# A change to a kernel

A Trainium2 kernel in raw Bass. Each change is traced through the code before it is run; then its result is given, and at the end why.

## The inputs

From the reference program:

~~~python
D_MODEL = 1024
BATCH = 1
SEQ = 256
DEPTH = 2
MLA_HEADS = 8
MLA_NOPE = 64
MLA_ROPE = 32
MLA_V = 64
Q_LORA = 384
KV_LORA = 256
DSA_HEADS = 8
DSA_HEAD_DIM = 64
IDX_HEADS = 8
IDX_DIM = 32
TOPK_MAX = 256
D_FF = 2816
N_EXPERTS = 8
TOP_K = 2
D_FF_EXPERT = 3584
ROPE_THETA = 10000.0
Q_BLOCK = 128
NORM_EPS = 1e-5
MAX_POS_OFFSET = 1024
ALPHA = (2 * DEPTH) ** 0.25
BETA = (8 * DEPTH) ** -0.25
N_DENSE = (DEPTH + 1) // 2
N_MOE = DEPTH // 2
IN_SIZES = (
    Q_LORA,
    KV_LORA,
    MLA_ROPE,
    DSA_HEADS * DSA_HEAD_DIM,
    DSA_HEADS * DSA_HEAD_DIM,
    DSA_HEADS * DSA_HEAD_DIM,
    IDX_HEADS * IDX_DIM,
    IDX_DIM,
    IDX_HEADS,
    2 * D_MODEL,
)
D_IN = sum(IN_SIZES)
kernel_name = "hybrid_mla_dsa_deepnorm_moe"
_drawn_inputs = setup_inputs
def setup_inputs(seed: int = 0) -> dict:
    key = jax.random.key(seed)
    ks = jax.random.split(key, 24)
    def nrm(k, shape, fan_in, s=1.0):
        return jax.random.normal(k, shape, jnp.float32) * (s * fan_in ** -0.5)
    def gain(k, shape):
        return 1.0 + 0.01 * jax.random.normal(k, shape, jnp.float32)
    x = jax.random.normal(ks[0], (BATCH, SEQ, D_MODEL), jnp.float32)
    offset = jax.random.randint(ks[1], (BATCH, 1), 0, MAX_POS_OFFSET, dtype=jnp.int32)
    positions = offset + jnp.arange(SEQ, dtype=jnp.int32)[None, :]
    return {
        "x": x,
        "positions": positions,
        "w_in": nrm(ks[2], (DEPTH, D_MODEL, D_IN), D_MODEL),
        "mla_q_norm": gain(ks[3], (DEPTH, Q_LORA)),
        "w_uq": nrm(ks[4], (DEPTH, Q_LORA, MLA_HEADS * (MLA_NOPE + MLA_ROPE)), Q_LORA),
        "mla_kv_norm": gain(ks[5], (DEPTH, KV_LORA)),
        "w_ukv": nrm(ks[6], (DEPTH, KV_LORA, MLA_HEADS * (MLA_NOPE + MLA_V)), KV_LORA),
        "w_o_mla": nrm(ks[7], (DEPTH, MLA_HEADS * MLA_V, D_MODEL), MLA_HEADS * MLA_V, BETA),
        "w_o_dsa": nrm(ks[8], (DEPTH, DSA_HEADS * DSA_HEAD_DIM, D_MODEL), DSA_HEADS * DSA_HEAD_DIM, BETA),
        "w_out": nrm(ks[9], (DEPTH, D_MODEL, D_MODEL), D_MODEL, BETA),
        "ln1_g": gain(ks[10], (DEPTH, D_MODEL)),
        "ln1_b": 0.01 * jax.random.normal(ks[11], (DEPTH, D_MODEL), jnp.float32),
        "ln2_g": gain(ks[12], (DEPTH, D_MODEL)),
        "ln2_b": 0.01 * jax.random.normal(ks[13], (DEPTH, D_MODEL), jnp.float32),
        "dense_w1": nrm(ks[14], (N_DENSE, D_MODEL, D_FF), D_MODEL),
        "dense_w3": nrm(ks[15], (N_DENSE, D_MODEL, D_FF), D_MODEL),
        "dense_w2": nrm(ks[16], (N_DENSE, D_FF, D_MODEL), D_FF, BETA),
        "moe_router": nrm(ks[17], (N_MOE, D_MODEL, N_EXPERTS), D_MODEL),
        "moe_w1": nrm(ks[18], (N_MOE, N_EXPERTS, D_MODEL, D_FF_EXPERT), D_MODEL),
        "moe_w3": nrm(ks[19], (N_MOE, N_EXPERTS, D_MODEL, D_FF_EXPERT), D_MODEL),
        "moe_w2": nrm(ks[20], (N_MOE, N_EXPERTS, D_FF_EXPERT, D_MODEL), D_FF_EXPERT, BETA),
    }
def setup_inputs(seed=0):
    import zlib
    import numpy as np
    out = dict(_drawn_inputs(seed))
    spreads = {}
    factors = {'mla_q_norm': 8.0, 'mla_kv_norm': 8.0, 'ln1_g': 2.971, 'ln2_g': 2.952, 'ln2_b': 3.467}
    for name, (base, spread) in spreads.items():
        noise = np.random.default_rng([zlib.crc32(name.encode()), seed]).standard_normal(out[name].shape)
        drawn = base * np.exp(spread * noise) if base else spread * noise
        out[name] = __import__('jax').numpy.asarray(drawn.astype(out[name].dtype))
    for name, factor in factors.items():
        out[name] = (out[name] * factor).astype(out[name].dtype)
    return out
~~~

## The kernel

This version passes the check below. Parts that the changes do not touch are left out, as marked.

~~~python
from contextlib import ExitStack
import concourse.bass as bass
from concourse import mybir
ALU = mybir.AluOpType
ACT = mybir.ActivationFunctionType
F32 = mybir.dt.float32
F32R = mybir.dt.float32r
I32 = mybir.dt.int32
AX_X = mybir.AxisListType.X
P = 128
D = 1024
SEQ = 256
T = SEQ // P
DEPTH = 2
KD = D // P
# ... lines 16 to 23 left out
EXPERTS = 8
D_FFE = 3584
EPS = 1e-5
ALPHA = (2 * DEPTH) ** 0.25
# ... lines 28 to 40 left out
W = 512
# ... lines 42 to 45 left out
CAP = P
MASKED = -1e30
TAKEN = -3e38
# ... lines 49 to 51 left out
UNUSED = 3e38
# ... lines 53 to 58 left out
NF = RQ + RD
UNIT = 4 * W
RAW = 7
SPLIT = 3
HEAD, REST = 0, 1
DG = len(DENSE)
# ... lines 65 to 77 left out
STREAM = mixer_units(0) + ffn_units(DG) + mixer_units(1)
JOB = ffn_units(NG)
FIRST = len(STREAM)
# ... lines 81 to 90 left out
def build(nc, a, out):
    ctx = ExitStack()
    with ctx:
        def sb(name, shape, dt=F32):
            return ctx.enter_context(nc.sbuf_tensor(name, shape, dt))
        def sem(name):
            return ctx.enter_context(nc.semaphore(name))
# ... lines 98 to 109 left out
        split = fixed("split", [P, SPLIT, 2, UNIT], F32R)
        x = fixed("x", [P, T, D])
        r_xT = region(2 * KD * SEQ * 4)
        xT = put("xT", [P, 2, KD, SEQ], r_xT, F32R)
# ... lines 114 to 116 left out
        r_att = region((2 * 5 * SEQ + 2 * W) * 4)
        cT = put("cT", [P, 2, 5, SEQ], r_att, F32R)
        ropeA = put("ropeA", [P, W], r_att + 2 * 5 * SEQ * 4)
        ropeB = put("ropeB", [P, W], r_att + (2 * 5 * SEQ + W) * 4)
# ... lines 121 to 147 left out
        o_tok = [[proj[:, t, C_DQ + m * W:C_DQ + (m + 1) * W] for t in range(T)] for m in range(2)]
        silu = put("silu", [P, T, W], r_proj)
        hid = put("hid", [P, T, W], r_proj + 4096)
        hT = put("hT", [P, 2, 4, SEQ], r_proj + 8192, F32R)
        xeT = put("xeT", [P, 2, KD, CAP], r_proj + 16384, F32R)
        y = put("y", [P, T, D], r_proj + 24576)
        oe = put("oe", [P, D], r_dT)
        pick = put("pick", [P, T, CAP], r_km)
        comb_at = put("comb_at", [P, T, CAP], r_km + 1024)
        combT = put("combT", [P, SEQ], r_km + 2048)
        slot_no = put("slot_no", [P, 2 * CAP], r_km + 3072)
        before = put("before", [P, P], r_km + 4096)
        ones = put("ones", [P, P], r_km + 4608)
        wr = put("wr", [P, KD * EXPERTS], r_km + 5120)
        wrs = put("wrs", [P, 2, KD * EXPERTS], r_km + 5376, F32R)
# ... lines 163 to 169 stand in the diff
        rope32 = fixed("rope32", [P, T, 2, ROPE])
        rope64 = fixed("rope64", [P, T, 2, DH])
        gcol = fixed("gcol", [P, DEPTH, 5])
        expo = fixed("expo", [P, 1])
        stat = fixed("stat", [P, T, 2, 6])
# ... lines 175 to 181 left out
        flags = fixed("flags", [1, 64])
        jobs = fixed("jobs", [1, 32], I32)
        assert where[0] <= nc.sbuf_usable_end
        bank = [ctx.enter_context(nc.psum_tensor(f"bank{i}", [P, W], F32)) for i in range(8)]
        landed = [sem(f"landed{i}") for i in range(RAW)]
        heads_made, rests_made = sem("unit_heads_made"), sem("unit_rests_made")
        x_in, small_in, router_in, lnp_in, out_done = (sem(n) for n in ("x_in", "small_in", "router_in", "lnp_in", "out_done"))
        half_mm, w2_tile, ya_mm, w1_half, w3_half = (sem(n) for n in ("first_halves_mm", "w2_first_tile_mm", "mla_branch_mm", "w1_first_half_mm", "w3_first_half_mm"))
        c_rest, o_rest, m_rest, x_rest, h_rest, gat_rest, wr_ready = (
            sem(n) for n in ("latents_rest", "heads_rest", "merged_rest", "x_rest", "hidden_rest", "gathered_rest", "router_split"))
        consts = sem("consts_ready")
        sin_in, trig_done, tables = sem("sin_in_ready"), sem("trig_done"), sem("rope_tables_ready")
        proj_mm, proj_ev = sem("proj_mm"), sem("proj_evacuated")
        idx_roped, dsa_roped, kr_roped, qm_roped = (sem(n) for n in ("idx_roped", "dsa_roped", "kr_roped", "qm_roped"))
        idx_tr, idx_ev, dots_mm, relu_ev, scored, selected = (
            sem(n) for n in ("idx_turned", "idx_evacuated", "dots_mm", "relu_ready", "head_scored", "keys_selected"))
        sq_done, ms_ready, rms_ready, lat_norm, c_tr, c_ev = (
            sem(n) for n in ("squares_summed", "mean_square_ready", "rms_ready", "latents_normed", "latents_turned", "latents_evacuated"))
        uq_mm, uq_ev, ukv_mm, ukv_ev, kr_put = (sem(n) for n in ("uq_mm", "uq_evacuated", "ukv_mm", "ukv_evacuated", "key_rope_placed"))
        dsa_tr, dsa_ev, mq_tr, mq_ev, mk_tr, mk_ev = (
            sem(n) for n in ("dsa_turned", "dsa_evacuated", "mla_q_turned", "mla_q_evacuated", "mla_k_turned", "mla_k_evacuated"))
        qk_mm, row_max, probs, p_tr, p_ev, pv_mm, o_ev = (
            sem(n) for n in ("qk_mm", "row_max_ready", "probs_ready", "probs_turned", "probs_evacuated", "pv_mm", "heads_normed"))
        o_tr, oT_ev, y_mm, merged, m_tr, m_ev, out_mm = (
            sem(n) for n in ("heads_turned", "heads_evacuated", "branches_mm", "merged", "merged_turned", "merged_evacuated", "out_mm"))
# ... lines 207 to 214 stand in the diff
        pool_passed = sem("pool_passed_wait")
        dve_step, act_step, pool_step = sem("dve_step"), sem("act_step"), sem("pool_step")
        def number(unit):
            return STREAM.index(unit)
        def used_up(unit):
            kind = unit[0]
            if kind in ("w1", "w3"):
                full, half = (w1_mm, w1_half) if kind == "w1" else (w3_mm, w3_half)
                return (full, T * (unit[1] + 1)) if unit[2] else (half, unit[1] + 1)
            if kind == "w2":
                return w2_mm, 2 * unit[1] + unit[2] + 1
            l = unit[1]
            if kind == "in":
                return (proj_mm, T * NCH * l + T * (unit[2] + 1)) if unit[3] else (half_mm, HALVES * l + unit[2] + 1)
            if kind == "out":
                return (out_mm, 4 * l + 2 * (unit[2] + 1)) if unit[3] else (half_mm, HALVES * l + NCH + unit[2] + 1)
            if kind == "uq":
                return uq_mm, 4 * l + 2 * (unit[2] + 1)
            if kind == "ukv":
                return ukv_mm, 4 * (l + 1)
            return (ya_mm, 2 * l + unit[2] + 1) if kind == "oa" else (y_mm, 4 * l + 2 * (unit[2] + 1))
# ... lines 236 to 245 left out
        def source(unit):
            kind = unit[0]
            if kind == "in":
                c, n = CHUNKS[unit[2]]
                return by_k(a["w_in"][unit[1]], c, n, 4 * unit[3], 4), 4, n
            if kind == "out":
                return by_k(a["w_out"][unit[1]], unit[2] * W, W, 4 * unit[3], 4), 4, W
            if kind == "uq":
                return by_k(a["w_uq"][unit[1]], unit[2] * 384, 384, 0, 3), 3, 384
            if kind == "ukv":
                return by_k(a["w_ukv"][unit[1]], 0, 2 * W, 0, 2), 2, 2 * W
            if kind in ("oa", "ob"):
                return by_k(a[{"oa": "w_o_mla", "ob": "w_o_dsa"}[kind]][unit[1]], unit[2] * W, W, 0, 4), 4, W
            c, n = DENSE[unit[1]]
# ... lines 260 to 286 stand in the diff
            n = FIRST + m
            dve.wait_ge(heads_made, PER_JOB * j + (n + 1))
            dve.tensor_tensor(split[:, n % SPLIT, REST, :], raw[:, n % RAW, :],
# ... lines 290 to 295 stand in the diff
                    crowded = eng.value_load(jobs[0:1, bass.ds(e, 1)], min_val=0, max_val=1)
                    with eng.If(crowded > 0):
                        rank = eng.value_load(jobs[0:1, bass.ds(e + EXPERTS, 1)], min_val=0, max_val=4)
                        body(rank + EXPERTS, e)
            return many
        def all_jobs(eng, job):
            job(0, True)
            with eng.Fori(1, EXPERTS) as e:
                job(e, False)
            return crowded_experts(eng, lambda j, e: job(j, False))
        @block.sync
        def _(sp):
            sp.dma_start(x[:, :, :], a["x"][0].rearrange("(t p) d -> p t d", p=P)).then_inc(x_in, 16)
            for n, unit in enumerate(STREAM):
                if n >= RAW:
                    sp.wait_ge(rests_made, n - RAW + 1)
                src, k, cols = source(unit)
                sp.dma_start(as_weights(raw[:, n % RAW, :], k, cols), src).then_inc(landed[n % RAW], 16)
            def expert_stream(j, e):
                for m, (kind, g, half) in enumerate(JOB):
                    n = FIRST + m
                    w = a["moe_" + kind][0][e]
                    src = by_k(w, half * W, W, 4 * g, 4) if kind == "w2" else by_k(w, g * W, W, 4 * half, 4)
                    sp.wait_ge(rests_made, PER_JOB * j + (n - RAW + 1))
# ... lines 320 to 326 stand in the diff
                sp.dma_start(out[0, t * P:(t + 1) * P, :], x[:, t, :]).then_inc(out_done, 16)
            sp.wait_ge(out_done, T * 16)
        def slot_constants(pool):
            pool.wait_ge(merged, 4 * DEPTH)
            pool.memset(r_list[:, :, EXPERTS:16], UNUSED).then_inc(slot_ids, 1)
            pool.memset(ones[:, :], 1.0).then_inc(slot_ids, 1)
            pool.wait_ge(slot_ids, 2)
            pool.affine_select(out=before[:, :], in_=ones[:, :], compare_op=ALU.is_gt, fill=0.0,
                               base=0, pattern=[[1, P]], channel_multiplier=-1).then_inc(slot_ids, 1)
            pool.iota(slot_no[:, :], pattern=[[1, 2 * CAP]], base=0, channel_multiplier=0,
# ... lines 337 to 343 stand in the diff
                pool.tensor_copy(cur[:, 0:2], r_pos[:, :, bass.ds(e, 1)].rearrange("p t n -> p (t n)"))
                pool.tensor_copy(cur[:, 2:4], r_comb[:, :, bass.ds(e, 1)].rearrange("p t n -> p (t n)")).then_inc(cur_put, 1)
                pool.wait_ge(cur_put, j + 1)
                pool.wait_ge(gat_mm, 2 * j + CREDIT)
                pool.sem_inc(pool_passed, 1)
# ... lines 349 to 353 left out
                for t in range(T):
                    ins = pool.tensor_tensor(comb_at[:, t, :], pick[:, t, :], cur[:, 2 + t:3 + t].to_broadcast([P, CAP]), ALU.mult)
                ins.then_inc(comb_put, 1)
            pool.sem_inc(comb_put, CREDIT)
            with pool.Fori(0, EXPERTS) as e:
# ... lines 359 to 361 left out
        def _(pool):
            n = [0]
            def step(ins):
                n[0] += 1
                ins.then_inc(pool_step, 1)
                pool.wait_ge(pool_step, n[0])
# ... lines 368 to 375 left out
            pool.sem_inc(consts, 1)
            for l in range(DEPTH):
                for t in range(T):
                    k = T * l + t + 1
                    pool.wait_ge(ms_ready, k)
                    pool.tensor_tensor(rms[:, t, 2:4], rms[:, t, 0:2], expo[:, :].to_broadcast([P, 2]), ALU.pow).then_inc(rms_ready, 1)
# ... lines 382 to 400 left out
        def slots_of(g):
            return slice(g % 2 * CAP, (g % 2 + 1) * CAP)
        def act_dense(act):
# ... lines 404 to 416 left out
            for m, (kind, g, half) in enumerate(ffn_units(DG)):
# ... lines 418 to 423 left out
                make_head(act, MIXER + m + SPLIT)
        def router_weights(act):
            act.wait_ge(slot_ids, 4)
            act.dma_start(wr[:, :].rearrange("p (k e) -> p k e", k=KD), a["moe_router"][0].rearrange("(k p) e -> p k e", p=P)).then_inc(router_in, 16)
            act.wait_ge(router_in, 16)
            act.copy(wrs[:, HEAD, :], wr[:, :]).then_inc(wr_ready, 1)
        def act_experts(act):
            act.wait_ge(chosen, 1)
            act.activation(r_exp, r_exp, ACT.Exp).then_inc(exp_done, 1)
            def expert_out(j, h):
                act.wait_ge(w2_mm, 2 * NG * j + (2 * (DG + NG) - 1 + h))
                act.wait_ge(sc_mm, 4 * j + CREDIT)
                act.copy(oe[:, h * W:(h + 1) * W], bank[4 + h][:, :]).then_inc(oe_ev, 1)
            def job(j, is_first):
# ... lines 438 to 451 stand in the diff
                        act.wait_ge(w1_mm, NG * j + (T * DG + g + 1))
                        act.wait_ge(hid_ev, NG * j + (T * DG + max(g - 1, 0)))
                        act.activation(silu[:, g % 2, :], bank[2 * (g % 2)][:, :], ACT.Silu).then_inc(silu_ev, 1)
                    if m + SPLIT < PER_JOB:
                        job_head(act, j, m + SPLIT)
# ... lines 457 to 464 left out
            act.sem_inc(comb_ev, CREDIT)
            act.sem_inc(oe_ev, CREDIT)
            extra = all_jobs(act, job)
            for h in range(2):
                expert_out(extra + (EXPERTS - 1), h)
        @block.scalar
        def _(act):
# ... lines 472 to 481 left out
                        act.copy(xT[:, HEAD, 4 * h:4 * h + 4, t * P:(t + 1) * P], blocks(bank[n], 4)).then_inc(x_ev, 1)
            make_head(act, 0)
            turned_x(0)
            for n in range(1, SPLIT):
                make_head(act, n)
# ... lines 487 to 494 stand in the diff
                        k = T * c + t
                        act.wait_ge(proj_mm, T * NCH * l + k + 1)
                        src, dst = bank[k % 4], proj[:, t, c0:c0 + n]
                        raw_cols = max(0, min(n, C_GA - c0))
                        if raw_cols == n:
# ... lines 500 to 519 left out
                def relus(heads):
                    for h in heads:
# ... lines 522 to 525 left out
                        act.activation(relu[:, h % 4, :], bank[4 + h % 4][:, 0:384], ACT.Relu,
                                       scale=float(IDX_HEADS * IDX_DIM) ** -0.5).then_inc(relu_ev, 1)
# ... lines 528 to 536 left out
                for m in range(2 * NCH):
                    head(m + SPLIT)
# ... lines 539 to 553 left out
                for h in range(2):
                    head(2 * NCH + h + SPLIT)
# ... lines 556 to 558 left out
                head(2 * NCH + 2 + SPLIT)
# ... lines 560 to 568 left out
                def exps(u):
                    k = 16 * l + u
                    scale = float(QK if u < 8 else DH) ** -0.5
# ... lines 572 to 595 left out
                for m in range(21, 29):
                    head(m + SPLIT)
# ... lines 598 to 612 left out
        def rest_of(dve, dst, src, done):
            return dve.tensor_tensor(dst[REST], src, dst[HEAD].bitcast(F32), ALU.subtract).then_inc(done, 1)
        def dve_dense(dve, step, layer_norm, first_half_stats, add_residual):
            def hidden(g):
                n = DENSE[g][1]
                for t in range(T):
# ... lines 619 to 623 left out
                    dve.tensor_tensor(hid[:, t, 0:n], silu[:, t, 0:n], bank[1 + 2 * t][:, 0:n], ALU.mult).then_inc(hid_ev, 1)
# ... lines 625 to 629 left out
            for m, (kind, g, half) in enumerate(ffn_units(DG)):
# ... lines 631 to 638 left out
                    first_half_stats(lambda t: add_residual(t, 0, 4 + 2 * t))
                if m < PER_DENSE - 1:
                    make_rest(dve, MIXER + m + SPLIT)
            def second_half(t):
                dve.wait_ge(*((w2_mm, 2 * DG) if t else (w2_tile, 2 * DG)))
                add_residual(t, 1, 5 + 2 * t)
# ... lines 645 to 700 stand in the diff
                    dve.wait_ge(w3_mm, NG * j + k)
                    dve.wait_ge(h_tr, NG * j + (k - (2 if g else 1)))
                    dve.tensor_tensor(hid[:, g % 2, :], silu[:, g % 2, :], bank[1 + 2 * (g % 2)][:, :], ALU.mult).then_inc(hid_ev, 1)
                def turned(g):
                    dve.wait_ge(h_ev, NG * j + (T * DG + g + 1))
                    rest_of(dve, [hT[:, i, :, slots_of(g)] for i in (HEAD, REST)], blocks(bank[6], 4), h_rest)
                for m, (kind, g, half) in enumerate(JOB):
                    if (kind, half) == ("w3", 1):
                        hidden(g)
                    if m + SPLIT < PER_JOB:
                        job_rest(dve, j, m + SPLIT)
# ... lines 712 to 715 left out
            dve.sem_inc(y_add, CREDIT)
            extra = all_jobs(dve, job)
            add_up(extra + (EXPERTS - 1))
            dve.wait_ge(y_add, 4 * extra + (4 * EXPERTS + CREDIT))
        @block.vector
        def _(dve):
            n = [0]
            def step(ins):
                n[0] += 1
                ins.then_inc(dve_step, 1)
                dve.wait_ge(dve_step, n[0])
            def angles():
# ... lines 728 to 730 left out
                for t in range(T):
                    for h in range(2):
                        ins = dve.tensor_scalar(trig[:, t, h * NF:(h + 1) * NF], invf[:, :], posf[:, t:t + 1], None, ALU.mult)
                step(ins)
                for h in range(2):
                    cols = slice(h * NF, (h + 1) * NF)
                    step(dve.tensor_scalar(turns[:, :, cols], trig[:, :, cols], 1.0 / TWO_PI, 0.25 * h, ALU.mult, ALU.add))
                step(dve.tensor_scalar(turns[:, :, :], turns[:, :, :], ROUND, None, ALU.add))
                step(dve.tensor_scalar(turns[:, :, :], turns[:, :, :], ROUND, None, ALU.subtract))
                for part in (hi, mid, lo):
                    step(dve.scalar_tensor_tensor(out=trig[:, :, :], in0=turns[:, :, :], scalar=-part, in1=trig[:, :, :],
                                                  op0=ALU.mult, op1=ALU.add))
                step(dve.tensor_scalar(trig[:, :, NF:2 * NF], trig[:, :, NF:2 * NF], HALF_PI, None, ALU.add))
                dve.tensor_scalar(trig[:, :, :], trig[:, :, :], PI_F, -PI_F, ALU.min, ALU.max).then_inc(sin_in, 1)
            def rope_tables():
                dve.wait_ge(trig_done, 1)
                for tab, f0, nf in ((rope32, 0, RQ), (rope64, RQ, RD)):
# ... lines 748 to 750 left out
                    dve.tensor_scalar(tab[:, :, 1, 0:nf], s_, -1.0, None, ALU.mult)
                    step(dve.tensor_copy(tab[:, :, 1, nf:2 * nf], s_))
            def rope(v, t, heads, d, tab, done=None):
                h2 = d // 2
                c_ = tab[:, t, 0:1, :].to_broadcast([P, heads, d])
                A = ropeA[:, 0:heads * d].rearrange("p (h d) -> p h d", h=heads)
                B = ropeB[:, 0:heads * d].rearrange("p (h d) -> p h d", h=heads)
                dve.tensor_tensor(A, v, c_, ALU.mult)
                dve.tensor_tensor(B[:, :, 0:h2], v[:, :, h2:d], tab[:, t, 1:2, 0:h2].to_broadcast([P, heads, h2]), ALU.mult)
                step(dve.tensor_tensor(B[:, :, h2:d], v[:, :, 0:h2], tab[:, t, 1:2, h2:d].to_broadcast([P, heads, h2]), ALU.mult))
                ins = dve.tensor_tensor(v, A, B, ALU.add)
# ... lines 762 to 769 left out
            def add_residual(t, h, b):
                step(dve.scalar_tensor_tensor(out=x[:, t, h * W:(h + 1) * W], in0=x[:, t, h * W:(h + 1) * W], scalar=ALPHA,
                                              in1=bank[b][:, :], op0=ALU.mult, op1=ALU.add))
            def heads_of(v, heads):
                return v.rearrange("p (h d) -> p h d", h=heads)
            def half_stats(src, t, h):
                step(dve.bn_stats(stat[:, t, h, :], src[:, t, h * W:(h + 1) * W]))
            def first_half_stats(add, src=x):
                for t in range(T):
                    add(t)
                    half_stats(src, t, 0)
            def layer_norm(k, src, second_half, turned=None):
                def statistics(t):
# ... lines 783 to 785 left out
                    dve.tensor_scalar(rstd[:, t, 0:1], mv[:, t, 1:2], EPS, None, ALU.add).then_inc(ln_var, 1)
                def centre(t):
                    dve.wait_ge(lnp_in, 32 * (k + 1))
                    step(dve.scalar_tensor_tensor(out=x[:, t, :], in0=src[:, t, :], scalar=mv[:, t, 0:1], in1=lnp[:, 0, :],
                                                  op0=ALU.subtract, op1=ALU.mult))
                def scale(t):
                    dve.wait_ge(ln_rstd, T * k + t + 1)
                    dve.scalar_tensor_tensor(out=x[:, t, :], in0=x[:, t, :], scalar=rstd[:, t, 1:2], in1=lnp[:, 1, :],
                                             op0=ALU.mult, op1=ALU.add).then_inc(ln_done, 1)
# ... lines 795 to 807 left out
            make_rest(dve, 0)
            for t in range(T):
                for h in range(2):
                    rest_x(0, t, h)
            for unit in range(1, SPLIT):
                make_rest(dve, unit)
            angles()
            dve.wait_ge(consts, 1)
# ... lines 816 to 823 stand in the diff
                        step(dve.tensor_scalar(rms[:, t, 0:1], rms[:, t, 0:1], 1.0 / Q_LORA, EPS, ALU.mult, ALU.add))
                        dve.tensor_scalar(rms[:, t, 1:2], rms[:, t, 1:2], 1.0 / KV_LORA, EPS, ALU.mult, ALU.add).then_inc(ms_ready, 1)
                def latents_normed():
                    for t in range(T):
                        dve.wait_ge(rms_ready, T * l + t + 1)
                        dve.tensor_scalar(proj[:, t, C_Q:C_KV], proj[:, t, C_Q:C_KV], rms[:, t, 2:3], None, ALU.mult)
                        dve.tensor_scalar(proj[:, t, C_KV:C_KR], proj[:, t, C_KV:C_KR], rms[:, t, 3:4], None, ALU.mult).then_inc(lat_norm, 1)
# ... lines 831 to 836 left out
                def ropes_indexer():
                    dve.wait_ge(proj_ev, T * NCH * l + 10)
                    for t in range(T):
# ... lines 840 to 842 left out
                        dve.tensor_copy(ik4, proj[:, t:t + 1, C_IK:C_IW].to_broadcast([P, 4, IDX_DIM])).then_inc(idx_roped, 1)
                def scores(heads):
                    dve.wait_ge(idx_tr, T * (l + 1))
                    for h in heads:
                        dve.wait_ge(relu_ev, IDX_HEADS * l + h + 1)
                        for t in range(T):
# ... lines 849 to 851 left out
                            ins = dve.scalar_tensor_tensor(out=score[:, t, 0:keys], in0=part, scalar=proj[:, t, C_IW + h:C_IW + h + 1],
                                                           in1=prev, op0=ALU.mult, op1=ALU.add)
                        ins.then_inc(scored, 1)
                        dve.wait_ge(scored, IDX_HEADS * l + h + 1)
                def best_keys(rounds):
                    for r in rounds:
# ... lines 858 to 860 left out
                        for t in range(T):
                            keys = (t + 1) * P
                            ins = dve.match_replace(out=score[:, t, 0:keys], in_to_replace=top8[:, t, :],
                                                    in_values=score[:, t, 0:keys], imm_value=TAKEN)
                        step(ins)
                def selection():
                    for t in range(T):
                        keys = (t + 1) * P
                        step(dve.tensor_scalar(select[:, t, 0:keys], score[:, t, 0:keys], TAKEN * 0.5, MASKED, ALU.is_gt, ALU.mult))
                        step(dve.tensor_tensor(select[:, t, 0:keys], select[:, t, 0:keys], causal[:, t, 0:keys], ALU.add))
                def latents_rest():
                    for t in range(T):
                        dve.wait_ge(c_ev, T * l + t + 1)
                        for k in range(5):
                            at = slice(t * P, (t + 1) * P)
                            ins = dve.scalar_tensor_tensor(out=cT[:, REST, k, at], in0=bank[4 + 2 * t + k // 4][:, (k % 4) * P:(k % 4 + 1) * P],
                                                           scalar=gcol[:, l, k:k + 1], in1=cT[:, HEAD, k, at].bitcast(F32),
                                                           op0=ALU.mult, op1=ALU.subtract)
                        ins.then_inc(c_rest, 1)
                R = N_SEL // 8
                for m in range(2 * NCH):
                    rest(m + SPLIT)
# ... lines 883 to 904 left out
                for t in range(T):
# ... lines 906 to 910 left out
                    dve.tensor_copy(heads_of(km[:, t, :], HEADS)[:, :, NOPE:QK],
                                    proj[:, t:t + 1, C_KR:C_DQ].to_broadcast([P, HEADS, ROPE])).then_inc(kr_put, 1)
# ... lines 913 to 920 left out
                def maxima(u):
                    k = 16 * l + u
                    mask = causal if u < 8 else select
                    scale = float(QK if u < 8 else DH) ** -0.5
# ... lines 925 to 927 left out
                    for t in range(T):
                        lo_, keys = t * P, (t + 1) * P
                        ins = dve.tensor_tensor_reduce(sm[:, u % NSM, lo_:lo_ + keys], bank[u % 2][:, lo_:lo_ + keys],
                                                       mask[:, t, 0:keys], 1.0, FLOOR, ALU.add, ALU.max, mx[:, u, t:t + 1])
                    step(ins)
                    dve.tensor_scalar(mx[:, u, :], mx[:, u, :], -scale, None, ALU.mult).then_inc(row_max, 1)
                def norm_heads(m):
                    dve.wait_ge(pv_mm, 16 * l + 8 * (m + 1))
                    for t in range(T):
                        step(dve.reciprocal(rden[:, t, :], den[:, 8 * m:8 * m + 8, t]))
                        dve.tensor_tensor(heads_of(o_tok[m][t], HEADS), heads_of(bank[4 + 2 * m + t][:, :], HEADS),
                                          rden[:, t, :].unsqueeze(2).to_broadcast([P, HEADS, VDIM]), ALU.mult).then_inc(o_ev, 1)
                for u in range(16):
                    maxima(u)
                    if u == 4:
                        rest(19 + SPLIT)
                    if u == 8:
                        rest(20 + SPLIT)
# ... lines 946 to 952 left out
                def merge(h):
                    for t in range(T):
                        ga, gb = proj[:, t, C_GA + h * W:C_GA + (h + 1) * W], proj[:, t, C_GB + h * W:C_GB + (h + 1) * W]
                        dve.wait_ge(y_mm, 4 * l + 2 * h + t + 1)
                        dve.tensor_tensor(ga, ga, bank[4 * (1 - h) + t][:, :], ALU.mult)
                        step(dve.tensor_tensor(gb, gb, bank[4 * (1 - h) + 2 + t][:, :], ALU.mult))
                        dve.tensor_tensor(ga, ga, gb, ALU.add).then_inc(merged, 1)
# ... lines 960 to 966 left out
                for m in range(21, 28):
# ... lines 968 to 971 left out
                    if (l, m) == (1, 26):
                        dve.wait_ge(wr_ready, 1)
                        dve.tensor_tensor(wrs[:, REST, :], wr[:, :], wrs[:, HEAD, :].bitcast(F32), ALU.subtract).then_inc(wr_ready, 1)
                    if m == 27:
                        first_half_stats(lambda t: out_half(t, 0))
                    rest(m + SPLIT)
# ... lines 978 to 980 left out
                        merged_rest(1)
                if l == 0:
                    layer_norm(0, x, lambda t: out_half(t, 1), 1)
                    rest(28 + SPLIT)
                    dve_dense(dve, step, layer_norm, first_half_stats, add_residual)
# ... lines 986 to 991 stand in the diff
        def product(pe, out_, act_, w, first, last):
            pe.matmul(out_, act_[REST], w[HEAD], start=first, stop=False)
            pe.matmul(out_, act_[HEAD], w[HEAD], start=False, stop=False)
            return pe.matmul(out_, act_[HEAD], w[REST], start=False, stop=last)
        def split_ready(pe, n):
            pe.wait_ge(rests_made, n + 1)
        def x_at(k, t):
            return [xT[:, i, k, t * P:(t + 1) * P] for i in (HEAD, REST)]
        def cols(w, k, c0=0, n=None):
            return [v[:, k, c0:(c0 + n if n else None)] for v in w]
        def pe_mixer(pe, l, tp, fresh_x):
            base = T * NCH * l
            def unit(*u):
                n = number(u)
                split_ready(pe, n)
                return halves(n, *source(u)[1:])
            def chunk(c, half):
                n = CHUNKS[c][1]
                w = unit("in", l, c, half)
                for t in range(T):
# ... lines 1012 to 1016 left out
                    for i in range(4):
                        ins = product(pe, bank[k % 4][:, 0:n], x_at(4 * half + i, t), cols(w, i),
# ... lines 1019 to 1060 left out
            for h in range(2):
                w = unit("uq", l, h)
                for t in range(T):
                    for i in range(3):
                        ins = product(pe, bank[4 + 2 * t + h][:, 0:384], c_at(i, t), cols(w, i), i == 0, i == 2)
# ... lines 1066 to 1141 left out
            def branch(name, m, h):
                w = unit(name, l, h)
                for t in range(T):
                    for i in range(4):
                        ins = product(pe, bank[4 * (1 - h) + 2 * m + t][:, :], [oT[:, s_, m, i, t * P:(t + 1) * P] for s_ in (HEAD, REST)],
                                      cols(w, i), i == 0, i == 3)
# ... lines 1148 to 1151 left out
            def turn_merged(h):
                for t in range(T):
                    pe.wait_ge(merged, 4 * l + 2 * h + t + 1)
                    for i in range(4):
                        ins = tp(bank[4 * (1 - h) + t][:, i * P:(i + 1) * P], proj[:, t, C_GA + h * W + i * P:C_GA + h * W + (i + 1) * P])
                    ins.then_inc(m_tr, 1)
            def out_projection(h, half):
                w = unit("out", l, h, half)
                for t in range(T):
                    for i in range(4):
                        ins = product(pe, bank[4 + 2 * (1 - h) + t][:, :], x_at(4 * half + i, t), cols(w, i),
# ... lines 1163 to 1179 left out
        def pe_dense(pe, tp, fresh_x):
# ... lines 1181 to 1186 left out
            for m, (kind, g, half) in enumerate(ffn_units(DG)):
                n = MIXER + m
                split_ready(pe, n)
                w = halves(n, *source(STREAM[n])[1:])
                n_hid = DENSE[g][1]
                if kind == "w2":
                    pe.wait_ge(h_rest, T * (g + 1))
                    for t in range(T):
                        for i in range(n_hid // P):
                            ins = product(pe, bank[4 + 2 * t + half][:, :], [hT[:, s_, i, t * P:(t + 1) * P] for s_ in (HEAD, REST)],
                                          cols(w, i), g == 0 and i == 0, g == DG - 1 and i == n_hid // P - 1)
# ... lines 1198 to 1200 left out
                else:
                    full, first_half, b = (w1_mm, w1_half, 0) if kind == "w1" else (w3_mm, w3_half, 1)
                    for t in range(T):
# ... lines 1204 to 1207 left out
                        for i in range(4):
                            ins = product(pe, bank[2 * t + b][:, 0:n_hid], x_at(4 * half + i, t), cols(w, i),
# ... lines 1210 to 1214 left out
                    if (kind, g, half) == ("w3", 0, 1):
                        turn(0)
        def pe_experts(pe, tp, fresh_x):
            pe.wait_ge(wr_ready, 2)
            w = [wrs[:, i, :].rearrange("p (k e) -> p k e", k=KD) for i in (HEAD, REST)]
# ... lines 1220 to 1236 stand in the diff
                    pe.wait_ge(oe_ev, 2 * j + (h + 1 + CREDIT))
                    for t in range(T):
                        pe.matmul(bank[SCATTER[h][t]][:, :], combT[:, t * P:(t + 1) * P], oe[:, h * W:(h + 1) * W],
                                  start=True, stop=True).then_inc(sc_mm, 1)
            def job(j, is_first):
# ... lines 1242 to 1251 left out
                if not is_first:
# ... lines 1253 to 1260 left out
                for m, (kind, g, half) in enumerate(JOB):
                    n = FIRST + m
                    w = halves(n, 4, W)
# ... lines 1264 to 1272 left out
                    if kind == "w2":
                        for i in range(4):
                            ins = product(pe, bank[4 + half][:, :], [hT[:, s_, i, slots_of(g)] for s_ in (HEAD, REST)], cols(w, i),
                                          g == 0 and i == 0, g == NG - 1 and i == 3)
                        ins.then_inc(w2_mm, 1)
                    else:
                        full, first_half, b1 = (w1_mm, w1_half, 0) if kind == "w1" else (w3_mm, w3_half, 1)
                        for i in range(4):
                            ins = product(pe, bank[2 * (g % 2) + b1][:, :], [xeT[:, s_, 4 * half + i, :] for s_ in (HEAD, REST)],
                                          cols(w, i), half == 0 and i == 0, half == 1 and i == 3)
# ... lines 1283 to 1292 left out
            for ready in (gat_mm, comb_tr, sc_mm):
                pe.sem_inc(ready, CREDIT)
            extra = all_jobs(pe, job)
            scatter(extra + (EXPERTS - 1))
        @block.tensor
        def _(pe):
# ... lines 1299 to 1334 left out
~~~

## The check

Each version is built for the chip and then run in the instruction-level simulator with its race detector on. The run must end, and the outputs must be finite and agree with the reference within bounds. A version can fail by a data race, a semaphore race, a deadlock, NaN or inf, wrong values, a read of memory that it has not written, or a refusal by the build. The simulator fills memory that was never written with NaN and refuses most reads of bytes that still belong to an earlier tile. The race detector takes semaphore waits and drains, with what follows from them, as order. Queue order serves between TensorE's matmuls and transposes, except in the row-tile case below; on another engine it does not order a compute instruction's write after an earlier compute instruction's read, whatever the distance. It also counts as data races, when nothing orders them, two engines on one PSUM bank and 32-partition quadrant, reads included; two matmuls from different row tiles of one tiling mode into one bank and quadrant; and two Pool instructions in which different Q7 cores both read or both write the same 16 partitions, the cores being counted from each operand's start partition. A wait on an engine's compute instruction covers its earlier compute instructions. Most reads of SBUF or PSUM bytes last written under another tensor's name are refused, padding included.

## Change 1, to the kernel above

~~~diff
--- before.py
+++ after.py
@@ -163,7 +163,7 @@
         small = put("small", [P, 192], r_vm)
         rt = small[:, 0:160].rearrange("p (t n) -> p t n", t=T)
         r_list, r_top, r_keys = rt[:, :, 0:16], rt[:, :, 16:24], rt[:, :, 24:32]
-        r_sel, r_exp, r_comb, r_pos, r_cnt = (rt[:, :, 32 + 8 * i:40 + 8 * i] for i in range(5))
+        r_sel, r_exp, r_comb, r_pos = (rt[:, :, 32 + 8 * i:40 + 8 * i] for i in range(4))
         r_one = rt[:, :, 72:76]
         cur = small[:, 160:164]
         ident = fixed("ident", [P, P])
@@ -207,8 +207,8 @@
         ln_var, ln_rstd, ln_done, x_tr, x_ev = (sem(n) for n in ("ln_variance", "ln_rstd", "ln_done", "x_turned", "x_evacuated"))
         w1_mm, w3_mm, silu_ev, hid_ev, h_tr, h_ev, w2_mm = (
             sem(n) for n in ("w1_mm", "w3_mm", "silu_ready", "hidden_ready", "hidden_turned", "hidden_evacuated", "w2_mm"))
-        route_mm, chosen, exp_done, pos_mm, routed = (
-            sem(n) for n in ("router_mm", "experts_chosen", "router_exp_done", "positions_mm", "routed"))
+        route_mm, chosen, exp_done, pos_mm, placed, routed = (
+            sem(n) for n in ("router_mm", "experts_chosen", "router_exp_done", "positions_mm", "places_ready", "routed"))
         slot_ids, cur_put, pick_put, comb_put = (sem(n) for n in ("slot_ids_ready", "expert_column_ready", "pick_ready", "combine_ready"))
         gat_mm, gat_ev, comb_tr, comb_ev, oe_ev, sc_mm, y_add = (
             sem(n) for n in ("gather_mm", "gather_evacuated", "combine_turned", "combine_evacuated", "expert_out_ready", "scatter_mm", "y_added"))
@@ -260,27 +260,26 @@
             if kind == "w2":
                 return by_k(a["dense_w2"][0], unit[2] * W, W, c // P, n // P), n // P, W
             return by_k(a["dense_" + kind][0], c, n, 4 * unit[2], 4), 4, n
+        def shape_of(n):
+            return source(STREAM[n])[1:] if n < FIRST else (4, W)
         def as_weights(view, k, n):
             return view[:, 0:k * n].rearrange("p (k n) -> p k n", k=k)
         def halves(n, k, cols):
             return [as_weights(split[:, n % SPLIT, i, :], k, cols) for i in (HEAD, REST)]
         def make_head(act, n):
-            unit = STREAM[n]
-            _, k, cols = source(unit)
+            k, cols = shape_of(n)
             act.wait_ge(landed[n % RAW], 16 * (n // RAW + 1))
             if n >= SPLIT:
                 act.wait_ge(*used_up(STREAM[n - SPLIT]))
             act.copy(split[:, n % SPLIT, HEAD, 0:k * cols], raw[:, n % RAW, 0:k * cols]).then_inc(heads_made, 1)
         def make_rest(dve, n):
-            _, k, cols = source(STREAM[n])
+            k, cols = shape_of(n)
             dve.wait_ge(heads_made, n + 1)
             dve.tensor_tensor(split[:, n % SPLIT, REST, 0:k * cols], raw[:, n % RAW, 0:k * cols],
                               split[:, n % SPLIT, HEAD, 0:k * cols].bitcast(F32), ALU.subtract).then_inc(rests_made, 1)
         def job_head(act, j, m):
             n = FIRST + m
             act.wait_ge(landed[n % RAW], j * (16 * PER_JOB // RAW) + 16 * (n // RAW + 1))
-            if m < SPLIT:
-                act.wait_ge(*used_up(STREAM[n - SPLIT]))
             act.wait_ge(*job_used_up(j, m - SPLIT))
             act.copy(split[:, n % SPLIT, HEAD, :], raw[:, n % RAW, :]).then_inc(heads_made, 1)
         def job_rest(dve, j, m):
@@ -290,6 +289,7 @@
                               split[:, n % SPLIT, HEAD, :].bitcast(F32), ALU.subtract).then_inc(rests_made, 1)
         block = ctx.enter_context(nc.Block())
         def crowded_experts(eng, body):
+            eng.wait_ge(routed, 1)
             many = eng.value_load(jobs[0:1, 2 * EXPERTS:2 * EXPERTS + 1], min_val=0, max_val=4)
             with eng.If(many > 0):
                 with eng.Fori(0, EXPERTS) as e:
@@ -320,7 +320,6 @@
                     sp.dma_start(as_weights(raw[:, n % RAW, :], 4, W), src).then_inc(landed[n % RAW], 16)
             with sp.Fori(0, EXPERTS) as e:
                 expert_stream(e, e)
-            sp.wait_ge(routed, 1)
             crowded_experts(sp, expert_stream)
             for t in range(T):
                 sp.wait_ge(ln_done, T * (2 * DEPTH - 1) + t + 1)
@@ -337,7 +336,7 @@
                       allow_small_or_imprecise_dtypes=True).then_inc(slot_ids, 1)
             pool.wait_ge(slot_ids, 4)
         def pool_experts(pool):
-            pool.wait_ge(routed, 1)
+            pool.wait_ge(placed, 1)
             def one_hots(j, e, half):
                 ids = slot_no[:, half * CAP:(half + 1) * CAP]
                 pool.wait_ge(comb_put, j + CREDIT)
@@ -438,14 +437,15 @@
                 def turned(g):
                     act.wait_ge(h_tr, NG * j + (T * DG + g + 1))
                     act.copy(hT[:, HEAD, :, slots_of(g)], blocks(bank[6], 4)).then_inc(h_ev, 1)
-                for h in range(2):
-                    job_head(act, j, h)
-                    if not is_first:
+                if not is_first:
+                    for h in range(2):
+                        job_head(act, j, h)
                         expert_out(j - 1, h)
                 for h in range(2):
                     act.wait_ge(gat_mm, 2 * j + (h + 1 + CREDIT))
                     act.copy(xeT[:, HEAD, 4 * h:4 * h + 4, :], blocks(bank[6 + h], 4)).then_inc(gat_ev, 1)
-                job_head(act, j, 2)
+                if not is_first:
+                    job_head(act, j, 2)
                 for m, (kind, g, half) in enumerate(JOB):
                     up_end = (kind, half) == ("w1", 1)
                     if up_end:
@@ -487,8 +487,7 @@
             for l in range(DEPTH):
                 first = LAYER * l
                 def head(m):
-                    if first + m < FIRST:
-                        make_head(act, first + m)
+                    make_head(act, first + m)
                 def chunk(c):
                     c0, n = CHUNKS[c]
                     for t in range(T):
@@ -645,56 +644,58 @@
             layer_norm(1, x, second_half, 2)
         def dve_experts(dve, step):
             dve.wait_ge(slot_ids, 4)
+            lg = bank[6][:, 0:T * EXPERTS].rearrange("p (t e) -> p t e", t=T)
+            step(dve.memset(r_keys[:, :, 2:8], UNUSED))
+            dve.wait_ge(route_mm, T)
+            step(dve.tensor_copy(r_list[:, :, 0:EXPERTS], lg))
             for t in range(T):
-                lg = bank[6 + t]
-                dve.wait_ge(route_mm, t + 1)
-                step(dve.tensor_copy(r_list[:, t, 0:EXPERTS], lg[:, 0:EXPERTS]))
-                step(dve.max(r_top[:, t, :], r_list[:, t, 0:EXPERTS]))
-                dve.tensor_copy(r_keys[:, t, 0:2], r_top[:, t, 0:2])
-                step(dve.memset(r_keys[:, t, 2:8], UNUSED))
-                step(dve.match_replace(out=r_list[:, t, :], in_to_replace=r_keys[:, t, :], in_values=r_list[:, t, :],
-                                       imm_value=TAKEN))
-                step(dve.tensor_scalar(r_sel[:, t, :], r_list[:, t, 0:EXPERTS], TAKEN * 0.5, None, ALU.is_lt))
-                step(dve.tensor_scalar(r_one[:, t, 0:1], r_top[:, t, 0:1], -1.0, None, ALU.mult))
-                step(dve.tensor_scalar(r_exp[:, t, :], lg[:, 0:EXPERTS], r_one[:, t, 0:1], None, ALU.add))
-            dve.memset(flags[:, :], 0.0).then_inc(chosen, 1)
-            dve.wait_ge(chosen, 1)
-            dve.wait_ge(exp_done, 1)
+                ins = dve.max(r_top[:, t, :], r_list[:, t, 0:EXPERTS])
+            step(ins)
+            step(dve.tensor_copy(r_keys[:, :, 0:2], r_top[:, :, 0:2]))
             for t in range(T):
-                step(dve.tensor_tensor(r_exp[:, t, :], r_exp[:, t, :], r_sel[:, t, :], ALU.mult))
-                step(dve.reduce_sum(r_one[:, t, 1:2], r_exp[:, t, :], AX_X))
-                step(dve.reciprocal(r_one[:, t, 2:3], r_one[:, t, 1:2]))
-                step(dve.tensor_scalar(r_comb[:, t, :], r_exp[:, t, :], r_one[:, t, 2:3], None, ALU.mult))
+                ins = dve.match_replace(out=r_list[:, t, :], in_to_replace=r_keys[:, t, :], in_values=r_list[:, t, :],
+                                        imm_value=TAKEN)
+            step(ins)
+            step(dve.tensor_scalar(r_sel, r_list[:, :, 0:EXPERTS], TAKEN * 0.5, None, ALU.is_lt))
+            dve.tensor_tensor(r_exp, lg, r_top[:, :, 0:1].to_broadcast([P, T, EXPERTS]), ALU.subtract).then_inc(chosen, 1)
+            step(dve.memset(flags[:, :], 0.0))
             dve.wait_ge(pos_mm, 1)
-            for t in range(T):
-                step(dve.tensor_scalar(r_pos[:, t, :], bank[6][:, t * EXPERTS:(t + 1) * EXPERTS], 1.0, None, ALU.add))
-                step(dve.tensor_tensor(r_pos[:, t, :], r_pos[:, t, :], r_sel[:, t, :], ALU.mult))
-                step(dve.tensor_scalar(r_pos[:, t, :], r_pos[:, t, :], -1.0, None, ALU.add))
+            pos = bank[7][:, 0:T * EXPERTS].rearrange("p (t e) -> p t e", t=T)
+            step(dve.scalar_tensor_tensor(out=r_pos, in0=pos, scalar=1.0, in1=r_sel, op0=ALU.add, op1=ALU.mult))
+            step(dve.tensor_scalar(r_pos, r_pos, -1.0, None, ALU.add))
             E = EXPERTS
             over, s1, s2, s4 = (flags[0:1, i * 16:(i + 1) * 16] for i in range(4))
-            step(dve.tensor_scalar(over[:, E:2 * E], bank[6][0:1, 2 * E:3 * E], float(CAP), None, ALU.is_gt))
+            step(dve.tensor_scalar(over[:, E:2 * E], bank[7][0:1, 2 * E:3 * E], float(CAP), None, ALU.is_gt))
+            dve.wait_ge(exp_done, 1)
+            step(dve.tensor_tensor(r_exp, r_exp, r_sel, ALU.mult))
+            step(dve.reduce_sum(r_one[:, :, 1:2], r_exp, AX_X))
+            step(dve.reciprocal(r_one[:, :, 2:3], r_one[:, :, 1:2]))
+            dve.tensor_tensor(r_comb, r_exp, r_one[:, :, 2:3].to_broadcast([P, T, EXPERTS]), ALU.mult).then_inc(placed, 1)
             for src, dst, by in ((over, s1, 1), (s1, s2, 2), (s2, s4, 4)):
                 step(dve.tensor_tensor(dst[:, E:2 * E], src[:, E:2 * E], src[:, E - by:2 * E - by], ALU.add))
             step(dve.tensor_copy(jobs[0:1, 0:E], over[:, E:2 * E]))
             step(dve.tensor_tensor(jobs[0:1, E:2 * E], s4[:, E:2 * E], over[:, E:2 * E], ALU.subtract))
-            dve.tensor_copy(jobs[0:1, 2 * E:2 * E + 1], s4[:, 2 * E - 1:2 * E]).then_inc(routed, 1)
-            for t in range(T):
-                step(dve.tensor_scalar(y[:, t, :], x[:, t, :], ALPHA, None, ALU.mult))
+            step(dve.tensor_copy(jobs[0:1, 2 * E:2 * E + 1], s4[:, 2 * E - 1:2 * E]))
+            dve.sem_inc(routed, 1)
             def add_up(j):
                 for h in range(2):
                     for t in range(T):
                         dve.wait_ge(sc_mm, 4 * j + (2 * h + t + 1 + CREDIT))
                         dve.tensor_tensor(y[:, t, h * W:(h + 1) * W], y[:, t, h * W:(h + 1) * W], bank[SCATTER[h][t]][:, :], ALU.add).then_inc(y_add, 1)
             def job(j, is_first):
-                for m in range(2):
-                    job_rest(dve, j, m)
+                if not is_first:
+                    for m in range(2):
+                        job_rest(dve, j, m)
                 for h in range(2):
                     dve.wait_ge(gat_ev, 2 * j + (h + 1))
                     rest_of(dve, [xeT[:, i, 4 * h:4 * h + 4, :] for i in (HEAD, REST)], blocks(bank[6 + h], 4), gat_rest)
                 if not is_first:
                     dve.wait_ge(y_add, 4 * j - 4 + CREDIT)
                     add_up(j - 1)
-                job_rest(dve, j, 2)
+                    job_rest(dve, j, 2)
+                else:
+                    for t in range(T):
+                        step(dve.tensor_scalar(y[:, t, :], x[:, t, :], ALPHA, None, ALU.mult))
                 def hidden(g):
                     k = T * DG + g + 1
                     dve.wait_ge(silu_ev, NG * j + k)
@@ -816,8 +817,7 @@
             for l in range(DEPTH):
                 first = LAYER * l
                 def rest(m):
-                    if first + m < FIRST:
-                        make_rest(dve, first + m)
+                    make_rest(dve, first + m)
                 def latents():
                     for t in range(T):
                         dve.wait_ge(sq_done, T * l + t + 1)
@@ -986,6 +986,7 @@
                     make_rest(dve, LAYER + SPLIT - 1)
                 else:
                     layer_norm(2, x, lambda t: out_half(t, 1), 3)
+                    rest(28 + SPLIT)
                     dve_experts(dve, step)
                     first_half_stats(lambda t: None, y)
                     layer_norm(3, y, lambda t: None)
@@ -1220,17 +1221,16 @@
             for t in range(T):
                 fresh_x(3, t)
                 for i in range(KD):
-                    ins = product(pe, bank[6 + t][:, 0:EXPERTS], x_at(i, t), cols(w, i), i == 0, i == KD - 1)
+                    ins = product(pe, bank[6][:, t * EXPERTS:(t + 1) * EXPERTS], x_at(i, t), cols(w, i), i == 0, i == KD - 1)
                 ins.then_inc(route_mm, 1)
             pe.wait_ge(chosen, 1)
-            b = bank[6]
+            b = bank[7]
             E = EXPERTS
             pe.matmul(b[:, 0:E], before[:, :], r_sel[:, 0, :], start=True, stop=True)
             pe.matmul(b[:, E:2 * E], ones[:, :], r_sel[:, 0, :], start=True, stop=False)
             pe.matmul(b[:, E:2 * E], before[:, :], r_sel[:, 1, :], start=False, stop=True)
             pe.matmul(b[:, 2 * E:3 * E], ones[:, :], r_sel[:, 0, :], start=True, stop=False)
             pe.matmul(b[:, 2 * E:3 * E], ones[:, :], r_sel[:, 1, :], start=False, stop=True).then_inc(pos_mm, 1)
-            pe.wait_ge(routed, 1)
             def scatter(j):
                 pe.wait_ge(comb_ev, j + (1 + CREDIT))
                 for h in range(2):
~~~

### Trace

1. The hunks in order.
- `r_cnt` is dropped from `small`.
- Semaphore `placed` is added.
- `shape_of` replaces the `STREAM[n]` lookup in `make_head` and `make_rest`. `job_head` loses its `used_up` wait.
- `crowded_experts` waits on `routed`, and sync's own wait goes.
- Pool waits on `placed`.
- ACT job 0 skips heads 0 to 2. ACT `head` is unconditional.
- `dve_experts` is batched over `t`: logits in bank 6, positions in bank 7, `y` scaling moved into job 0, rests 0 to 2 skipped there.
- DVE `rest` is unconditional, with `rest(28 + SPLIT)` added at l=1.
- PE puts both router outputs in bank 6 and positions in bank 7, and loses its `routed` wait.

2. Layout of `small`. `r_sel` 32:40, `r_exp` 40:48, `r_comb` 48:56, `r_pos` 56:64, and `r_one` stays at 72:76. The removed name held 64:72, which no printed line uses. Nothing shifts.

3. Is each expert unit converted exactly once? `2 * NCH` inputs plus two uq and one ukv end at index 20. Branches take 21 to 24 and out 25 to 28, so `MIXER` is 29 and `FIRST = LAYER + 29`. At l=1, ACT `head(m + SPLIT)` for m=26, 27, 28 makes FIRST, FIRST+1, FIRST+2. DVE makes the first two at m=26 and 27 and the third by the added `rest(28 + SPLIT)`. Job 0 then begins at `m + SPLIT` = 3. Counts reach FIRST+3 before job 0 and FIRST+PER_JOB after it, as `PER_JOB * j + (n + 1)` expects.

4. Are slots and shapes right for these three? `shape_of` gives (4, 512) for n >= FIRST, which is 2048 elements, the full `UNIT`. `STREAM[n - SPLIT]` indexes at most FIRST-1, so it is in range. The landed wait `16 * (n // RAW + 1)` equals `job_head`'s at j=0. Sync issues FIRST+m after `rests_made` reaches n-6, which needs no expert rest for m = 0..2. For j >= 1, `job_used_up(j, m - SPLIT)` remains; the removed wait concerned mixer units only, consumed before job 0.

5. Can the earlier heads deadlock? ACT head(29) waits for unit 26's matmuls, head(30) for 27, head(31) for 28. At l=1 DVE waits `wr_ready` at m=26, and the place of `router_weights` on ACT is left out. Suppose it followed all the heads. PE units 26 to 28 would need their rests, made at m=23 to 25, and the merged second half. Is `merged_rest(1)` before m=26? It stands after `rest(m + SPLIT)` in the loop body. At l=0 and m=26 that rest already needs head(29), hence unit 26 (out half 1). It likely runs at m <= 25 in a program that terminates. Unit 27 writes banks 6 and 7 and unit 28 writes banks 4 and 5 from `4 + 2 * (1 - h) + t`, whose contents merge(0) consumed earlier. PE can finish them without DVE reaching past `wr_ready`. If `router_weights` comes before m=26, its earlier neighbours are unchanged. No cycle arises either way.

6. The last rest. `rest(31)` after `layer_norm(2, ...)` waits on ACT head(31), which waits `out_mm` 8. The l=0 branch has the same sequence: layer norm, then `rest(28 + SPLIT)`. On PE's side, the extra DVE wait therefore depends only on already completed work.

7. Router bank 6. t=0 fills columns 0:8 and t=1 fills 8:16. The second `start` clears written bits over the bank, as the Trainium skill's PSUM page states, but not data. The t=0 group is already closed, so its sums stay. DVE waits `route_mm` T=2 before touching the bank, so no collision with the second group occurs. The 3-D view covers only written columns 0:16.

8. Batched selection. The `r_keys` memset is stepped, then the logits are copied and stepped. Two `max` calls write separate `t` rows and the last is stepped; a wait on it covers the first. The key copy, two `match_replace` calls and `r_sel` are each stepped likewise. Columns 8:16 of `r_list` come from Pool, guarded by `slot_ids` 4. `r_exp` is `lg - top`, one PSUM and one SBUF input, the same value as adding the negated maximum. Its completion raises `chosen`; `r_sel` is already complete for PE and `r_exp` for ACT.

9. Exp against DVE. ACT rewrites `r_exp` in place. DVE touches only `flags`, `r_pos` and bank 7 until `wait_ge(exp_done, 1)`. Multiply, reduce along the last axis to [P, T, 1], reciprocal and broadcast multiply follow, each dependency stepped.

10. Bank 7 positions. PE writes bank 7 while DVE may still read bank 6: different banks. `fresh_x(3, 1)` precedes the last router group, with its body left out; the old code wrote bank 7 right after it too. Columns 0:16 hold the two position groups and 16:24 the counts. Each later `start` finds the preceding group finished. DVE reads after `pos_mm`. `(pos + 1) * sel - 1` matches the former three operations.

11. Does PE without `routed` overwrite banks 6 or 7 early? The gather needs picks, and Pool makes them only after `placed`. `placed` rides on the `r_comb` instruction, after stepped reads of bank 7 and after `chosen`'s bank 6 read. The gather's waits are in left-out lines, but its data comes through Pool. `r_pos` is stepped before `placed`, and `r_comb` is complete at it, so `cur` gets finished values.

12. The job list. `flags` is cleared and stepped before `over`; columns 0:8 stay zero, so the shifts by 1, 2 and 4 read zeros. All three writes to `jobs` are stepped, then `sem_inc(routed, 1)` runs. A sequencer increment alone would not prove completion, but the step wait precedes it. Every `value_load` of `jobs` now sits behind `eng.wait_ge(routed, 1)`; DVE reaches its own wait after incrementing.

13. The moved `y`. Bytes r_proj+24576 to +32768 lie above `xeT`, which ends at 24576. DVE writes `y` in job 0 and steps it, and `add_up(0)` first runs in job 1. `x` is only read meanwhile, and the old `proj` reads ended in the merged transposes before the final projection.

14. ACT and DVE job 1. ACT does heads 0 and 1 interleaved with `expert_out(0, h)`, then head 2 after the gather, as before. DVE does rests 0 and 1, gather rests, `add_up(0)`, rest 2: also unchanged.

15. Weighing. No certain fault was found. The riskiest new access is the gather's reuse of banks 6 and 7 without `routed`, closed by `.then_inc(placed, 1)` and Pool's `wait_ge(placed, 1)`. The early heads are the second risk, closed in step 5. Remaining doubt lies in hidden gather and bank lines. The forecast is a pass.

Verdict before the run: it passes the check (chance of passing: 88 in 100).

### Result

The version passed the check.

## Why change 1 passed

A near version failed with a data race:

~~~text
PsumBankConflict: PSUM bank conflict (core 0): PE WRITE(bank7) and the earlier DVE READ(bank7) both use PSUM bank 7, partitions 0-31, and nothing orders them: the earlier instruction is DVE instruction #709 and engine PE is only synchronized with DVE instructions through #708.
Prior Instruction I-3905 : DVE TensorScalarPtr out=[dt.float32@flags_105_set+8:[[64, 1], [1, 8]]] in=[dt.float32@bank7_set+16:[[512, 1], [1, 8]], 128] op0=AluOpType.is_gt reverse0=False op1=AluOpType.bypass reverse1=False apply_transpose=False is_tensor_scalar_addr=False is_scalar_tensor_tensor=False is_tensor_tensor_scan=False negate_second_output=False  update:S[dve_step]++1
[cut]
~~~

From that version to this one:

~~~diff
--- before.py
+++ after.py
@@ -664,4 +664,7 @@
             step(dve.scalar_tensor_tensor(out=r_pos, in0=pos, scalar=1.0, in1=r_sel, op0=ALU.add, op1=ALU.mult))
             step(dve.tensor_scalar(r_pos, r_pos, -1.0, None, ALU.add))
+            E = EXPERTS
+            over, s1, s2, s4 = (flags[0:1, i * 16:(i + 1) * 16] for i in range(4))
+            step(dve.tensor_scalar(over[:, E:2 * E], bank[7][0:1, 2 * E:3 * E], float(CAP), None, ALU.is_gt))
             dve.wait_ge(exp_done, 1)
             step(dve.tensor_tensor(r_exp, r_exp, r_sel, ALU.mult))
@@ -669,7 +672,4 @@
             step(dve.reciprocal(r_one[:, :, 2:3], r_one[:, :, 1:2]))
             dve.tensor_tensor(r_comb, r_exp, r_one[:, :, 2:3].to_broadcast([P, T, EXPERTS]), ALU.mult).then_inc(placed, 1)
-            E = EXPERTS
-            over, s1, s2, s4 = (flags[0:1, i * 16:(i + 1) * 16] for i in range(4))
-            step(dve.tensor_scalar(over[:, E:2 * E], bank[7][0:1, 2 * E:3 * E], float(CAP), None, ALU.is_gt))
             for src, dst, by in ((over, s1, 1), (s1, s2, 2), (s2, s4, 4)):
                 step(dve.tensor_tensor(dst[:, E:2 * E], src[:, E:2 * E], src[:, E - by:2 * E - by], ALU.add))
~~~

The fragile place is the last read of bank 7 by the Vector engine. This change lets Pool start on `pool.wait_ge(placed, 1)` and removes PE's `pe.wait_ge(routed, 1)`. After that, `placed` is what keeps the expert gather off bank 7, which holds the positions. ACT reads the gather from `blocks(bank[6 + h], 4)`, so its second half lands in bank 7. The gather's own lines are left out, and the route through Pool's pick is likely.

What keeps it right is that `over` is computed with `step(...)` from `bank[7][0:1, 2 * E:3 * E]` before the `r_comb` instruction that carries `.then_inc(placed, 1)`. A wait on that instruction therefore covers the read.

The near version computed `over` just after `r_comb`. Its message names the pair: a PE write and DVE #709, an `is_gt` read of bank 7 into `flags`, with PE "only synchronized with DVE instructions through #708". That #708 is the `placed` instruction is likely, because it stands directly before the read there. Moving the read above `placed` is the only difference between the versions. The deciding rule is the check's: a wait on an engine's compute instruction covers its earlier compute instructions, and two engines on one PSUM bank and quadrant need order. The Trainium skill's PSUM page likewise says that such an overlap is a hardware error on trn2. The near version was not run on a chip.

The trace in hindsight. The forecast was right. Step 11 decided it: `placed` "rides on the `r_comb` instruction, after stepped reads of bank 7", which is exactly the order the near version lacked.

Step 9 is false in one place: "DVE touches only `flags`, `r_pos` and bank 7". The `r_pos` instruction also reads `in1=r_sel`. That read is harmless, since `r_sel` was stepped earlier.

Step 10 is false where it says that PE writes bank 7 "while DVE may still read bank 6". PE waits for `chosen` first, and `chosen` rides on the `r_exp` instruction, the last read of the logits in bank 6. Step 5 is incomplete about banks 4 and 5: `turn_merged(0)` writes them again after `merge(0)`, so `merge(0)` is not what frees them for unit 28. Neither slip changes the forecast.

Step 5 rested partly on left-out lines, for the places of `router_weights` and `merged_rest(1)`. Step 11 rested on the unprinted gather waits, and step 10 on the body of `fresh_x`. The pass settles for the simulator that no deadlock or race arises there, and nothing about the chip.

To carry over. When a consumer's wait is moved from a later semaphore to an earlier one, list every read of the PSUM banks that the consumer's successors will overwrite, and check that each is a compute instruction standing, on the same engine, before the compute instruction that raises the earlier semaphore, or is ordered by another wait or a drain.
